# Block with attention, state-space and mLSTM mixing, then a gated feed-forward

A Trainium2 kernel in raw Bass, and a series of changes to it. Each change is traced through the code, then its result is given.

The sync engine streams the weights unit by unit into the three slots of `wraw`. The scalar engine copies each unit into `whi`, and the vector engine, or the Pool engine for `POOL_UNITS`, writes the remainder into `wlo`, so that the tensor engine can multiply with split operands. Units 0 to 23 cover the twelve column groups of `w_in`, units 24 to 31 cover `w_out`, and the later ones serve the feed-forward steps. Between units the scalar, vector and tensor engines each run a list of jobs keyed by slot, which carry the convolutions, the state-space scan, the mLSTM and the attention through shared PSUM banks. Semaphores such as `unit_done`, `hi_done`, `lo_done` and `lo_pool` order the slots, and the semaphores that the jobs raise order the rest.

## The inputs

The reference program's inputs, by name, type and shape:

~~~text
x: float32 [1, 256, 1024]
norm1_w: float32 [1, 1024]
w_in: float32 [1, 1024, 6168]
q_norm_w: float32 [1, 64]
k_norm_w: float32 [1, 64]
ssm_conv_w: float32 [1, 4, 1536]
ssm_conv_b: float32 [1, 1536]
ssm_dt_bias: float32 [1, 16]
ssm_a_log: float32 [1, 16]
ssm_d: float32 [1, 16]
ssm_norm_w: float32 [1, 1024]
mlstm_conv_w: float32 [1, 4, 1024]
mlstm_conv_b: float32 [1, 1024]
mlstm_i_bias: float32 [1, 4]
mlstm_f_bias: float32 [1, 4]
mlstm_norm_w: float32 [1, 512]
w_out: float32 [1, 2048, 1024]
norm2_w: float32 [1, 1024]
ffn_w_up: float32 [1, 1024, 5632]
ffn_conv_w: float32 [1, 3, 2816]
ffn_conv_b: float32 [1, 2816]
ffn_w_down: float32 [1, 2816, 1024]
~~~

## The kernel

This version passes the check below. Parts that the changes do not touch are left out, as marked.

~~~python
from contextlib import ExitStack
import concourse.bass as bass
from concourse import mybir
F32 = mybir.dt.float32
F32R = mybir.dt.float32r
ACT = mybir.ActivationFunctionType
ALU = mybir.AluOpType
AX = mybir.AxisListType
P = 128
EPS = 1e-6
NEG = -1e30
def build(nc, A, out):
    _, T, D = A["x"].shape
    NT = T // P
    KD = D // P
    AW, DH = D // 2, 64
    AH = AW // DH
    SW = D
    SH, NG = SW // 64, 2
    MW = D // 2
    MH = MW // P
    FH = A["ffn_w_down"].shape[1]
    FC = FH // P
    FJ = FC // 2
    GC = 512
    SCALE_A = DH ** -0.5
    SCALE_M = float(P) ** -0.5
    VA = 132
    assert (T, D, SH, AH, MH) == (256, 1024, 16, 8, 4) and FC % 2 == 0 and FJ % 2 == 1
    o_z = 3 * AW
    o_xbc = o_z + SW
    o_dt = o_xbc + SW + 2 * NG * P
    o_mqk = o_dt + SH
    o_mv = o_mqk + 2 * MW
    o_mo = o_mv + MW
    o_if = o_mo + MW
    w_in, w_out = A["w_in"][0], A["w_out"][0]
    w_up, w_down = A["ffn_w_up"][0], A["ffn_w_down"][0]
    GROUPS = [o_xbc, o_xbc + GC, o_xbc + 2 * GC, o_mqk, o_mqk + GC, o_mv, 0, AW, o_mo, 2 * AW, o_z, o_z + GC]
    NCONV = 5
    G_MV, G_AQ, G_AK, G_MO, G_AV, G_Z = 5, 6, 7, 8, 9, 10
    OUT_PAIRS = [0, 12, 14, 2, 4, 6, 8, 10]
    U_OUT = 2 * len(GROUPS)
    U_FFN = U_OUT + len(OUT_PAIRS)
    SPLIT_LAST = range(21, 24)
    POOL_UNITS = (4, 6, 8, 10, 12)
    NR = 3
    with ExitStack() as ctx:
        def sb(name, shape, dt=F32):
            return ctx.enter_context(nc.sbuf_tensor(name, shape, dt))
        def sem(name):
            return ctx.enter_context(nc.semaphore(name))
        x_sb = sb("x_sb", [P, NT, D])
        wraw = sb("wraw", [P, NR, 2048])
        whi = sb("whi", [P, NR, 2048], F32R)
        wlo = sb("wlo", [P, NR, 2048], F32R)
        hT_hi = sb("hT_hi", [P, KD, T], F32R)
        hT_lo = sb("hT_lo", [P, KD, T], F32R)
# ... lines 59 to 121 left out
        pj = [ctx.enter_context(nc.psum_tensor(f"pj{i}", [P, 1024], F32)) for i in range(2)]
        mx = [ctx.enter_context(nc.psum_tensor(f"mx{i}", [P, 1024], F32)) for i in range(2)]
# ... lines 124 to 126 left out
        def four_of(ap):
            return ap.rearrange("p (b h) e -> p b h e", b=2)[:, :, :, 0:P + 1]
        C_DT, C_LD, C_DTE, C_EL = (0, 16), (32, 48), 64, 80
        C_G, C_ENM, C_WI = (96, 100), (104, 108), 112
# ... lines 131 to 147 left out
        def in_unit(u):
            g, half = divmod(u, 2)
            return w_in[half * 512:half * 512 + 512, GROUPS[g]:GROUPS[g] + GC].rearrange("(k p) n -> p k n", p=P)
        def out_unit(i):
            return w_out[OUT_PAIRS[i] * P:(OUT_PAIRS[i] + 2) * P, :].rearrange("(k p) n -> p k n", p=P)
        def up_unit(j, half, first_col):
            return w_up[half * 512:half * 512 + 512, bass.ds(j * 256 + first_col, 256)].rearrange("(k p) n -> p k n", p=P)
        def down_unit(j):
            return w_down[bass.ds(j * 256, 256), :].rearrange("(k p) n -> p k n", p=P)
        def step_unit(i, c):
            return i * 3 + (U_FFN + 2 + c)
        def step_slot(c):
            return (U_FFN + 2 + c) % NR
# ... lines 161 to 167 left out
        def step_landed(i, c):
            return i * (16 if c == 2 else 32) + landed(U_FFN + 2 + c)
        def up_count(i):
            return U_FFN + 2 if isinstance(i, int) and i == 0 else i * 3 + (U_FFN + 1)
# ... lines 172 to 177 left out
        def lo_ready(eng, u):
            if isinstance(u, int) and u in POOL_UNITS:
                eng.wait_ge(s.lo_pool, POOL_UNITS.index(u) + 1)
            elif isinstance(u, int):
                eng.wait_ge(s.lo_done, u + 1 - sum(v < u for v in POOL_UNITS))
            else:
                eng.wait_ge(s.lo_done, u + (1 - len(POOL_UNITS)))
        @block.sync
        def _(sp):
            def slot_free(u):
                if not isinstance(u, int) or u >= NR:
                    lo_ready(sp, u - NR)
            def dst(slot, k):
                return wraw[:, slot, :].rearrange("p (k n) -> p k n", k=k)
            def load_rows(name, row):
                view = "d k (c p) -> (d k c) p" if name.endswith("conv_w") else "d (c p) -> (d c) p"
                src = A[name].rearrange(view, p=P)
                return sp.dma_start(prow1[row:row + src.shape[0], :], src)
# ... lines 196 to 224 left out
            def load_up(u, slot, j, half):
                slot_free(u)
                d = dst(slot, 4)
                sp.dma_start(d[:, :, 0:256], up_unit(j, half, 0)).then_inc(wdma[slot], 16)
                sp.dma_start(d[:, :, 256:512], up_unit(j, half, FH)).then_inc(wdma[slot], 16)
            def load_down(u, slot, j):
                slot_free(u)
                sp.dma_start(dst(slot, 2), down_unit(j)).then_inc(wdma[slot], 16)
# ... lines 233 to 246 left out
        NCONST = 10
# ... lines 248 to 250 left out
            def const(ins):
                n[0] += 1
                ins.then_inc(s.consts, 1)
                pool.wait_ge(s.consts, n[0])
# ... lines 255 to 268 left out
            def split(u):
                pool.wait_ge(s.hi_done, u + 1)
                nc.gpsimd.tensor_tensor(wlo[:, u % NR, :], wraw[:, u % NR, :], whi[:, u % NR, :].bitcast(F32),
                                        ALU.subtract).then_inc(s.lo_pool, 1)
# ... lines 273 to 291 left out
        def _(act):
            def split(u, slot=None, count=None):
                if slot is None:
                    slot, count = u % NR, landed(u)
                act.wait_ge(wdma[slot], count)
                if not isinstance(u, int) or u >= NR:
                    act.wait_ge(s.unit_done, u - NR + 1)
                nc.scalar.copy(whi[:, slot, :], wraw[:, slot, :]).then_inc(s.hi_done, 1)
            def row_norm(ready, ssq, ms, rt, col, between=None):
                for t in range(NT):
                    if t and between:
                        split(between)
                    act.wait_ge(*ready[t])
                    nc.scalar.activation(junk, x_sb[:, t, :], ACT.Square,
                                         accum_out=stat[:, col + t:col + t + 1]).then_inc(ssq, 1)
                    act.wait_ge(ms, t + 1)
                    r = stat[:, col + 2 + t:col + 3 + t]
                    nc.scalar.activation(r, r, ACT.Sqrt).then_inc(rt, 1)
            def transposed_hi(ps_sem, hi_sem, dst, pcol, banks):
                for b in range(banks):
                    act.wait_ge(ps_sem, b + 1)
                    for i in range(2):
                        c = 2 * b + i
                        nc.scalar.activation(dst[:, c, :], bank[b][:, i * T:(i + 1) * T], ACT.Copy,
                                             scale=par[:, pcol + c:pcol + c + 1]).then_inc(hi_sem, 1)
            def group_computed(g):
                act.wait_ge(s.unit_done, 2 * g + 2)
            def conv_params(g, b, i, tap):
                c = (g - 3 if g >= 3 else g) * 4 + 2 * b + i
                return (p_mcw + 8 * tap + c, p_mcb + c) if g >= 3 else (p_scw + 12 * tap + c, p_scb + c)
# ... lines 322 to 330 left out
            def conv_act(g, b):
                act.wait_ge(s.conv_done, 2 * g + b + 1)
                c = (g - 3 if g >= 3 else g) * 4 + 2 * b
                nc.scalar.activation((mqkT if g >= 3 else xbcT)[:, c:c + 2, :], acc[:, b, :, :], ACT.Silu).then_inc(s.conv_act, 1)
            def rows_softplus():
                act.wait_ge(s.rows_abs, 1)
# ... lines 337 to 355 left out
            def bc_copy():
                act.wait_ge(s.bc_ps, 2)
                nc.scalar.copy(cb_b[:, :], bank[0]).then_inc(s.bc_copied, 1)
                nc.scalar.copy(btok[:, :, :].rearrange("p g n -> p (g n)"), bank[1][:, 0:NG * P]).then_inc(s.bc_copied, 1)
            def st_copy():
                act.wait_ge(s.st_ps, 1)
                nc.scalar.copy(st_b[:, :], mx[1][:, :]).then_inc(s.st_copied, 1)
# ... lines 363 to 370 left out
            def mv_copy():
                group_computed(G_MV)
                nc.scalar.copy(vaug[:, :, :, 0:P],
                               pj[G_MV % 2][:, :].rearrange("p (c h d) -> p c h d", c=NT, h=MH)).then_inc(s.mv_ready, 1)
            def cst_copy():
                act.wait_ge(s.cst_ps, 1)
                nc.scalar.copy(four_of(Cst), four).then_inc(s.cst_copied, 1)
            def nu0_copy():
                act.wait_ge(s.num0_ps, 1)
                nc.scalar.copy(four_of(nu[:, 0, :, :]), four).then_inc(s.nu_part, 1)
            def rows_split():
                act.wait_ge(s.rows_mx, 1)
                nc.scalar.copy(ld_hi[:, :], ld[:, :]).then_inc(s.rows_hi, 1)
                nc.scalar.copy(mrow_hi[:, :], mrow[:, :]).then_inc(s.rows_hi, 1)
            def qk_square(g):
                group_computed(g)
                nc.scalar.activation(qk_rows[:, g - G_AQ, :], pj[g % 2][:, :], ACT.Square).then_inc(s.qk_sq, 1)
            def qk_root(i):
                act.wait_ge(s.qk_ms, i + 1)
                r = sums2[:, i, :]
                nc.scalar.activation(r, r, ACT.Sqrt).then_inc(s.qk_rt, 1)
            def qk_evac(i):
                act.wait_ge(s.qkT_ps, i + 1)
                nc.scalar.activation(qkT[:, 4 * i:4 * i + 4, :], mx[0][:, :].rearrange("p (c t) -> p c t", c=4), ACT.Copy,
                                     scale=par[:, p_qn + i:p_qn + i + 1]).then_inc(s.qk_normed, 1)
            def av_copy():
                group_computed(G_AV)
                nc.scalar.copy(v_att, pj[G_AV % 2][:, :].rearrange("p (c n) -> p c n", c=NT)).then_inc(s.av_ready, 1)
            def mo_evac():
                group_computed(G_MO)
                nc.scalar.activation(so, pj[G_MO % 2][:, :].rearrange("p (c n) -> p c n", c=NT), ACT.Sigmoid).then_inc(s.mo_ready, 1)
            def z_evac(i):
                group_computed(G_Z + i)
                nc.scalar.activation(sz[:, :, i * GC:(i + 1) * GC],
                                     pj[(G_Z + i) % 2][:, :].rearrange("p (c n) -> p c n", c=NT), ACT.Silu).then_inc(s.z_ready, 1)
            def p_exp(h):
                act.wait_ge(s.p_masked, h + 1)
                for t, (a, b) in enumerate(((0, P), (P, 384))):
                    nc.scalar.activation(pr[:, h % 5, a:b], pr[:, h % 5, a:b], ACT.Exp, scale=SCALE_A,
                                         bias=sums[:, h, 2 + t:3 + t], accum_out=sums[:, h, 4 + t:5 + t]).then_inc(s.p_exp, 1)
            def pT_copy(h):
                act.wait_ge(s.pT_ps, h + 1)
                if h >= 4:
                    act.wait_ge(s.o_ps, h - 3)
                nc.scalar.copy(pT[:, h % 4, :], bank[2][:, 0:384]).then_inc(s.pT_copied, 1)
            def att_hi(r):
                act.wait_ge(s.o_ps, 2 * r + 2)
                nc.scalar.copy(mixT_hi[:, r, :], bank[3][:, 0:T]).then_inc(s.att_hi, 1)
            def m_norm(c):
                act.wait_ge(s.h_ready, c + 1)
                nc.scalar.activation(junk[:, c * 512:(c + 1) * 512].rearrange("p (h d) -> p h d", h=MH),
# ... lines 422 to 424 left out
            def y_norm():
                for c in range(NT):
                    act.wait_ge(s.yg_ready, c + 1)
                    if c:
                        act.wait_ge(s.yg_ssq, NG * c)
                    for g in range(NG):
                        nc.scalar.activation(junk[:, g * GC:(g + 1) * GC], xn[:, c, g * GC:(g + 1) * GC], ACT.Square,
                                             accum_out=stat[:, 16 + 2 * c + g:17 + 2 * c + g]).then_inc(s.yg_ssq, 1)
                act.wait_ge(s.yg_ms, 1)
                nc.scalar.activation(stat[:, 20:24], stat[:, 20:24], ACT.Sqrt).then_inc(s.yg_rt, 1)
            jobs, first_jobs = {}, {}
            def at(slot, job, *args):
                (first_jobs if slot in SPLIT_LAST else jobs).setdefault(slot, []).append((job, args))
            def first_at(slot, job, *args):
                first_jobs.setdefault(slot, []).insert(0, (job, args))
            at(0, rows_softplus)
            for g in range(NCONV):
                for b in range(2):
                    at(2 * g + 2, conv_base, g, b)
            for g in range(NCONV):
                for b in range(2):
                    at(2 * g + 3, conv_act, g, b)
            at(3, rows_exps)
            at(3, rows_split)
            at(5, w_exp)
            at(10, bc_copy)
            at(11, st_copy)
            at(12, mv_copy)
            for j in range(4):
                at(11 + 2 * j, seg_exp, j)
            at(14, qk_square, G_AQ)
            at(15, qk_root, 0)
            at(16, qk_evac, 0)
            at(16, qk_square, G_AK)
            at(17, qk_root, 1)
            at(18, qk_evac, 1)
            at(15, cst_copy)
            at(17, nu0_copy)
            at(18, mo_evac)
            at(19, m_norm, 0)
            at(20, av_copy)
            at(22, z_evac, 0)
            first_at(24, z_evac, 1)
            at(22, pT_copy, 2)
            for r in range(4):
                for h in (2 * r, 2 * r + 1):
                    at((19, 20, 22, 22)[r], p_exp, h)
                if r == 2:
                    at(22, pT_copy, 3)
                    at(22, att_hi, 0)
                if r > 0:
                    first_at(23 + r, att_hi, r)
            at(22, m_norm, 1)
            at(24, transposed_hi, s.mlT_ps, s.mlT_hi, mixT_hi[:, 4:8, :], p_mn, 2)
            for h in (0, 1, 4, 5, 6, 7):
                at(21 + h // 2, pT_copy, h)
            at(25, y_norm)
            at(27, transposed_hi, s.ssmT_ps, s.ssmT_hi, hT_hi, p_sn, 4)
            act.wait_ge(s.consts, 2)
            nc.scalar.copy(one_hot[:, :], ident[0:16, 0:16]).then_inc(s.one_hot_ready, 1)
            row_norm([(s.x_in0, 16), (s.x_in1, 16)], s.ssq1, s.ms1, s.rt1, 0)
            split(0)
            act.wait_ge(s.par_cols, 1)
            transposed_hi(s.hT_ps, s.hi_T, hT_hi, p_n1, 4)
            split(1)
            act.wait_ge(s.small_in, 16 * 8)
            act.wait_ge(s.consts, NCONST)
            nc.scalar.copy(w24hi, w24).then_inc(s.w24_hi, 1)
            for u in range(U_FFN - 1):
                for job, args in first_jobs.get(u, []):
                    job(*args)
                split(u + 2)
                for job, args in jobs.get(u, []):
                    job(*args)
            row_norm([(s.x2_ready, 1), (s.x2_ready, 2)], s.ssq2, s.ms2, s.rt2, 4, U_FFN + 1)
            transposed_hi(s.h2_ps, s.h2_hi, hT_hi, p_n2, 4)
            def gate_base(i, b):
                act.wait_ge(s.unit_done, up_count(i))
                for k in range(2):
                    nc.scalar.activation(acc[:, 0, k, :], pj[b][:, k * T:(k + 1) * T], ACT.Identity,
                                         bias=par[:, bass.ds(i * 2 + (p_fcb + k), 1)],
                                         scale=par[:, bass.ds(i * 2 + (p_fcw + 2 * FC + k), 1)]).then_inc(s.gbase, 1)
            def gate_act(i, first=False):
                act.wait_ge(s.gconv, i + 1)
                if not first:
                    act.wait_ge(s.glo, i)
                nc.scalar.activation(glu, acc[:, 0, :, :], ACT.Gelu).then_inc(s.gact, 1)
            def gate_hi(i, b):
                act.wait_ge(s.gprod, i + 1)
                nc.scalar.copy(gT_hi[:, b, :, :], glu).then_inc(s.ghi, 1)
            def step(i, b, first=False, last=False):
# ... lines 516 to 519 left out
                if last:
                    split(step_unit(FJ - 1, 0))
                else:
                    for c in range(2):
                        split(step_unit(i + 1, c), step_slot(c), step_landed(i + 1, c))
# ... lines 525 to 531 left out
        def _(dve):
            n = [0]
            def mark(ins):
                n[0] += 1
                ins.then_inc(s.vec, 1)
            def settled():
                dve.wait_ge(s.vec, n[0])
            def link(ins):
                mark(ins)
                settled()
            def heads(ap, k):
                return ap.unsqueeze(2).to_broadcast([P, ap.shape[1], k])
            def split(u, slot=None):
                if isinstance(u, int) and u in POOL_UNITS:
                    return
                if slot is None:
                    slot = u % NR
                dve.wait_ge(s.hi_done, u + 1)
                nc.vector.tensor_tensor(wlo[:, slot, :], wraw[:, slot, :], whi[:, slot, :].bitcast(F32),
                                        ALU.subtract).then_inc(s.lo_done, 1)
            def row_norm(ssq, ms, rt, rows, col, before=None):
                for t in range(NT):
                    if before:
                        before(t)
                    r = stat[:, col + 2 + t:col + 3 + t]
                    dve.wait_ge(ssq, t + 1)
                    nc.vector.tensor_scalar(r, stat[:, col + t:col + t + 1], 1.0 / D, EPS, ALU.mult, ALU.add).then_inc(ms, 1)
                    dve.wait_ge(rt, t + 1)
                    link(nc.vector.reciprocal(r, r))
                    nc.vector.tensor_scalar(xn[:, t, :], x_sb[:, t, :], r, None, ALU.mult).then_inc(rows, 1)
# ... lines 562 to 569 left out
            def norm1_param():
                dve.wait_ge(s.par_T, 1)
                nc.vector.tensor_copy(par[:, 0:8], pj[1][:, 0:8]).then_inc(s.par_cols, 1)
            def params():
                dve.wait_ge(s.par_T, 2)
                nc.vector.tensor_copy(par[:, 8:P + 4 * FC + 2], pj[1][:, 8:P + 4 * FC + 2]).then_inc(s.par_cols, 1)
            def rows_softplus():
# ... lines 577 to 589 left out
                link(nc.vector.scalar_tensor_tensor(out=r_u, in0=r_u, scalar=0.0, in1=r_l, op0=ALU.max, op1=ALU.add))
            def rows_scans():
                dve.wait_ge(s.expa_r, 1)
                link(nc.vector.tensor_scalar(r_dta, r_u[:, 0, :], expa[:, 0:1], -1.0, ALU.mult, ALU.mult))
                for c in range(NT):
                    q = slice(c * P, (c + 1) * P)
                    mark(nc.vector.tensor_tensor_scan(ld[:, q], ones[:, :], r_dta[:, q], 0.0, ALU.mult, ALU.add))
                    mark(nc.vector.tensor_tensor_scan(r_cumf[:, q], ones[0:4, :], r_u[0:4, 1, q], 0.0, ALU.mult, ALU.subtract))
                settled()
                link(nc.vector.tensor_tensor(r_g, r_li, r_cumf, ALU.subtract))
                link(nc.vector.tensor_tensor_scan(mrow[:, 0:P], ones[0:4, :], r_g[:, 0:P], 0.0, ALU.mult, ALU.max))
                link(nc.vector.tensor_tensor(mstart[:, :], r_cumf[:, P - 1:P], mrow[:, P - 1:P], ALU.add))
                link(nc.vector.tensor_tensor_scan(mrow[:, P:T], ones[0:4, :], r_g[:, P:T], mstart[:, 0:1], ALU.mult, ALU.max))
                nc.vector.tensor_tensor(r_enm, r_cumf, mrow[:, :], ALU.add).then_inc(s.rows_mx, 1)
            def rows_dec():
                dve.wait_ge(s.rows_ex, 4)
                nc.vector.tensor_tensor(r_dec[:, 0:P], r_dec[:, 0:P], r_u[:, 0, 0:P], ALU.mult).then_inc(s.rows_sc, 1)
            def rows_split():
                dve.wait_ge(s.rows_hi, 2)
                nc.vector.tensor_tensor(ld_lo[:, :], ld[:, :], ld_hi[:, :].bitcast(F32), ALU.subtract).then_inc(s.rows_lo, 1)
                nc.vector.tensor_tensor(mrow_lo[:, :], mrow[:, :], mrow_hi[:, :].bitcast(F32), ALU.subtract).then_inc(s.rows_lo, 1)
            def cols_copy():
                dve.wait_ge(s.cols_ps, 1)
                nc.vector.tensor_scalar(cols[:, C_LD[0]:C_DTE], bank[0][:, C_LD[0]:C_DTE], -1.0, None, ALU.mult).then_inc(s.cols_ready, 1)
                nc.vector.tensor_copy(cols[:, 0:C_LD[0]], bank[0][:, 0:C_LD[0]]).then_inc(s.cols_ready, 1)
                nc.vector.tensor_copy(cols[:, C_DTE:116], bank[0][:, C_DTE:116]).then_inc(s.cols_ready, 1)
            def conv_taps(g, b):
                dve.wait_ge(s.conv_base, 4 * g + 2 * b + 2)
                for back in (1, 2, 3):
                    for i in range(2):
                        c = (g - 3 if g >= 3 else g) * 4 + 2 * b + i
                        w = (p_mcw + 8 * (3 - back) if g >= 3 else p_scw + 12 * (3 - back)) + c
                        k = 2 * b + i
                        ins = nc.vector.scalar_tensor_tensor(out=acc[:, b, i, back:T], in0=pj[g % 2][:, k * T:(k + 1) * T - back],
                                                             scalar=par[:, w:w + 1], in1=acc[:, b, i, back:T],
                                                             op0=ALU.mult, op1=ALU.add)
                        if back == 3 and i == 1:
                            ins.then_inc(s.conv_done, 1)
                        else:
                            mark(ins)
                    if back < 3:
                        settled()
            def xs_evac(c, half):
                dve.wait_ge(s.xs_ps, 2 * c + half + 1)
                ps = bank[2 * c + half].rearrange("p (h d) -> p h d", h=8)
                cs = slice(half * GC, (half + 1) * GC)
                def of(ap):
                    return ap.rearrange("p (h d) -> p h d", h=8)
                nc.vector.tensor_tensor(of(xn[:, c, cs]), ps, heads(Dbc[:, 8 * half:8 * half + 8], 64), ALU.mult)
                if c == 0:
                    nc.vector.tensor_tensor(of(xw_b[:, cs]), ps, heads(cols[:, C_DTE + 8 * half:C_DTE + 8 * half + 8], 64), ALU.mult)
                d = C_DT[c] + 8 * half
                nc.vector.tensor_tensor(of(xdt[:, c, cs]), ps, heads(cols[:, d:d + 8], 64), ALU.mult).then_inc(s.xs_done, 1)
            def inter_evac():
                dve.wait_ge(s.inter_ps, 1)
                for g in range(NG):
# ... lines 646 to 669 left out
            def sw_evac(c):
                dve.wait_ge(s.sc_ps, c + 1)
                nc.vector.scalar_tensor_tensor(out=sw[:, c, :, :], in0=bank[3].rearrange("p (h t) -> p h t", h=MH),
                                               scalar=SCALE_M, in1=Wm[:, :, c, :], op0=ALU.mult, op1=ALU.mult).then_inc(s.sw_ready, 1)
            def int1_evac():
                dve.wait_ge(s.int1_ps, 1)
                wi = cols[:, C_WI:C_WI + 4].rearrange("p (b h) -> p b h", b=2).unsqueeze(3).to_broadcast([P, 2, 2, P + 1])
                nc.vector.tensor_tensor(four_of(nu[:, 1, :, :]), four, wi, ALU.mult).then_inc(s.int1_done, 1)
            def nu1_evac():
                dve.wait_ge(s.num1_ps, 1)
                dve.wait_ge(s.int1_done, 1)
                nv = four_of(nu[:, 1, :, :])
                nc.vector.tensor_tensor(nv, nv, four, ALU.add).then_inc(s.nu_part, 1)
            def m_rows(c):
                dve.wait_ge(s.nu_part, c + 1)
                den = stat[:, 24 + 4 * c:28 + 4 * c]
# ... lines 686 to 690 left out
                nc.vector.tensor_tensor(nv, nv, heads(den, P), ALU.mult).then_inc(s.h_ready, 1)
            def m_ssq(c):
                dve.wait_ge(s.mnorm_sq, c + 1)
                st = stat[:, 8 + 4 * c:12 + 4 * c]
                link(nc.vector.tensor_reduce(st, junk[:, c * 512:(c + 1) * 512].rearrange("p (h d) -> p h d", h=MH), AX.X, ALU.add))
                nc.vector.tensor_scalar(st, st, 1.0 / P, EPS, ALU.mult, ALU.add).then_inc(s.mnorm_ssq, 1)
            def m_gate(c):
                dve.wait_ge(s.mnorm_rt, c + 1)
                dve.wait_ge(s.mo_ready, 1)
# ... lines 700 to 709 left out
            def qk_scale(i):
# ... lines 711 to 713 left out
                nc.vector.tensor_tensor(qk_rows[:, i, :].rearrange("p (a d) -> p a d", d=DH),
                                        pj[(G_AQ + i) % 2][:, :].rearrange("p (a d) -> p a d", d=DH), heads(r, DH),
                                        ALU.mult).then_inc(s.qk_rows, 1)
            def p_mask(h):
                dve.wait_ge(s.s_ps, h + 1)
                if h >= 5:
# ... lines 720 to 726 left out
                nc.vector.tensor_scalar(sums[:, h, 2:4], sums[:, h, 0:2], -SCALE_A, None, ALU.mult).then_inc(s.p_masked, 1)
            def p_scale(h):
                dve.wait_ge(s.p_exp, 2 * h + 2)
                link(nc.vector.reciprocal(sums[:, h, 6:8], sums[:, h, 4:6]))
                for t, (a, b) in enumerate(((0, P), (P, 384))):
                    p = pr[:, h % 5, a:b]
                    nc.vector.tensor_scalar(p, p, sums[:, h, 6 + t:7 + t], None, ALU.mult).then_inc(s.p_scaled, 1)
            def att_lo(r):
                dve.wait_ge(s.att_hi, r + 1)
                nc.vector.tensor_tensor(mixT_lo[:, r, :], bank[3][:, 0:T], mixT_hi[:, r, :].bitcast(F32),
                                        ALU.subtract).then_inc(s.att_lo, 1)
            def y_gate():
                dve.wait_ge(s.y_added, 4)
                dve.wait_ge(s.z_ready, 2)
                for c in range(NT):
                    nc.vector.tensor_tensor(xn[:, c, :], xn[:, c, :], sz[:, c, :], ALU.mult).then_inc(s.yg_ready, 1)
            def y_scale():
                dve.wait_ge(s.yg_ssq, NT * NG)
                nc.vector.tensor_scalar(stat[:, 20:24], stat[:, 16:20], 1.0 / GC, EPS, ALU.mult, ALU.add).then_inc(s.yg_ms, 1)
                dve.wait_ge(s.yg_rt, 1)
                link(nc.vector.reciprocal(stat[:, 20:24], stat[:, 20:24]))
                for c in range(NT):
                    for g in range(NG):
                        y = xn[:, c, g * GC:(g + 1) * GC]
                        nc.vector.tensor_scalar(y, y, stat[:, 20 + 2 * c + g:21 + 2 * c + g], None, ALU.mult).then_inc(s.ssm_rows, 1)
            jobs, first_jobs = {}, {}
            def at(slot, job, *args):
                (first_jobs if slot in SPLIT_LAST else jobs).setdefault(slot, []).append((job, args))
            def first_at(slot, job, *args):
                first_jobs.setdefault(slot, []).insert(0, (job, args))
            at(0, params)
            at(0, rows_softplus)
            for g in range(NCONV):
                for b in range(2):
                    at(2 * g + 2, conv_taps, g, b)
            at(2, rows_scans)
            at(3, rows_dec)
            at(3, rows_split)
            at(5, cols_copy)
            for c in range(NT):
                for half in range(2):
                    at(7 + 2 * c, xs_evac, c, half)
            at(12, inter_evac)
            for j in range(4):
                at(12 + 2 * j, mt, j)
                at(14 + 2 * j, y_add, j)
            at(13, ktok_evac)
            at(14, sw_evac, 0)
            at(16, sw_evac, 1)
            for i in range(2):
                at(14 + 2 * i, qk_ssq, i)
                at(15 + 2 * i, qk_scale, i)
            at(18, m_rows, 0)
            at(19, m_ssq, 0)
            at(19, int1_evac)
            at(21, nu1_evac)
            at(21, m_rows, 1)
            for r in range(4):
                for job in (p_mask, p_scale):
                    for h in (2 * r, 2 * r + 1):
                        at((19, 20, 22, 22)[r], job, h)
                if r == 2:
                    at(22, att_lo, 0)
                if r > 0:
                    first_at(23 + r, att_lo, r)
            at(21, m_gate, 0)
            at(22, m_ssq, 1)
            at(23, m_gate, 1)
            at(24, transposed_lo, s.mlT_hi, s.mlT_lo, mixT_hi[:, 4:8, :], mixT_lo[:, 4:8, :], p_mn, 2)
            at(24, y_gate)
            at(25, y_scale)
            at(27, transposed_lo, s.ssmT_hi, s.ssmT_lo, hT_hi, hT_lo, p_sn, 4)
            row_norm(s.ssq1, s.ms1, s.rt1, s.xn_rows, 0)
            norm1_param()
            split(0)
            transposed_lo(s.hi_T, s.lo_T, hT_hi, hT_lo, p_n1, 4)
            split(1)
            dve.wait_ge(s.w24_hi, 1)
            nc.vector.tensor_tensor(w24lo, w24, w24hi.bitcast(F32), ALU.subtract).then_inc(s.w24_lo, 1)
            for u in range(U_FFN - 1):
                for job, args in first_jobs.get(u, []):
                    job(*args)
                split(u + 2)
                for job, args in jobs.get(u, []):
                    job(*args)
            def add_mix(t):
                if t == 0:
                    dve.wait_ge(s.x2_ps, 1)
                else:
                    dve.wait_ge(s.unit_done, U_FFN)
                nc.vector.tensor_tensor(x_sb[:, t, :], x_sb[:, t, :], pj[t][:, :], ALU.add).then_inc(s.x2_ready, 1)
                dve.wait_ge(s.x2_ready, t + 1)
            row_norm(s.ssq2, s.ms2, s.rt2, s.x2_rows, 4, add_mix)
            transposed_lo(s.h2_hi, s.h2_lo, hT_hi, hT_lo, p_n2, 4)
            split(U_FFN + 1)
            def gate_taps(i, b):
                dve.wait_ge(s.gbase, i * 2 + 2)
# ... lines 824 to 834 left out
            def gate_mul(i, b):
                dve.wait_ge(s.gact, i + 1)
                nc.vector.tensor_tensor(glu, glu, pj[b][:, 512:1024].rearrange("p (i t) -> p i t", i=2),
                                        ALU.mult).then_inc(s.gprod, 1)
            def gate_lo(i, b):
                dve.wait_ge(s.ghi, i + 1)
                nc.vector.tensor_tensor(gT_lo[:, b, :, :], glu, gT_hi[:, b, :, :].bitcast(F32), ALU.subtract).then_inc(s.glo, 1)
            def step(i, b, first=False, last=False):
# ... lines 843 to 846 left out
                if last:
                    split(step_unit(FJ - 1, 0))
                else:
                    for c in range(2):
                        split(step_unit(i + 1, c), step_slot(c))
# ... lines 852 to 862 left out
        def _(pe):
# ... lines 864 to 900 left out
            def transpose(dst, src, k=P):
                return nc.tensor.transpose(dst, src, ident[0:k, 0:k])
            def mm(dst, a, b, start=True, stop=True):
                return nc.tensor.matmul(dst, a, b, start=start, stop=stop)
            def turn_rows(rows_sem, ps_sem):
                for t in range(NT):
                    pe.wait_ge(rows_sem, t + 1)
                    for c in range(KD):
                        ins = transpose(bank[c // 2][:, (c % 2) * T + t * P:(c % 2) * T + (t + 1) * P], xn[:, t, c * P:(c + 1) * P])
                        if t == NT - 1 and c % 2:
                            ins.then_inc(ps_sem, 1)
            def params_turn():
                pe.wait_ge(s.par_in, 16 * 13)
                transpose(pj[1][:, 0:P], prow1)
                transpose(pj[1][:, P:P + 4 * FC + 2], prow2, 4 * FC + 2).then_inc(s.par_T, 1)
            def small_proj():
# ... lines 917 to 920 left out
                ins.then_inc(s.small_ps, 1)
            def cols_turn():
                pe.wait_ge(s.rows_sc, 1)
                pe.wait_ge(s.rows_ex, 4)
# ... lines 925 to 931 left out
                ins.then_inc(s.cols_ps, 1)
            def m_rows_out():
                pe.wait_ge(s.rows_lo, 2)
                pe.wait_ge(s.one_hot_ready, 1)
# ... lines 936 to 938 left out
                    ins = mm(mx[1][:, h * T:(h + 1) * T], w, mrow_lo[:, :], False, True)
                ins.then_inc(s.mb_ps, 1)
            def xs_turn():
                pe.wait_ge(s.conv_act, 4)
                pe.wait_ge(s.w_exp, MH * NT)
                for c in range(NT):
                    for half in range(2):
                        for i in range(4):
                            ins = transpose(bank[2 * c + half][:, i * P:(i + 1) * P], xbcT[:, 4 * half + i, c * P:(c + 1) * P])
                        ins.then_inc(s.xs_ps, 1)
            def bc():
                pe.wait_ge(s.conv_act, 6)
                pe.wait_ge(s.xs_done, 2)
                for g in range(NG):
                    for c in range(NT):
                        q = slice(c * P, (c + 1) * P)
                        k = 2 * g + c
                        ins = mm(bank[0][:, k * P:(k + 1) * P], xbcT[:, 8 + g, q], xbcT[:, 10 + g, q])
                ins.then_inc(s.bc_ps, 1)
                for g in range(NG):
                    ins = transpose(bank[1][:, g * P:(g + 1) * P], xbcT[:, 8 + g, 0:P])
                ins.then_inc(s.bc_ps, 1)
            def state():
                pe.wait_ge(s.bc_copied, 2)
                pe.wait_ge(s.xs_done, 4)
                for g in range(NG):
                    ins = mm(bank[2 + g], btok[:, g, :], xw_b[:, g * GC:(g + 1) * GC])
                ins.then_inc(s.st_ps, 1)
            def inter():
                pe.wait_ge(s.st_copied, 1)
                for g in range(NG):
                    ins = mm(bank[2 + g], xbcT[:, 10 + g, P:T], Sst[:, g, :])
                ins.then_inc(s.inter_ps, 1)
            def ld_out(j):
                if j == 0:
                    pe.wait_ge(s.bc_copied, 2)
                else:
                    pe.wait_ge(s.seg_exp, 4 * NT * j)
                if j == 3:
# ... lines 978 to 983 left out
            def y_out(j):
                pe.wait_ge(s.mt_ready, NT * (j + 1))
                if j == 0:
                    pe.wait_ge(s.inter_done, 1)
                else:
                    pe.wait_ge(s.y_added, j)
                    pe.wait_ge(*((s.cst_copied, 1), (s.nu_part, 1), (s.int1_done, 1))[j - 1])
# ... lines 991 to 1002 left out
            def scores(c):
                if c == 0:
                    pe.wait_ge(s.ktok_ready, 1)
                else:
                    pe.wait_ge(s.cst_copied, 1)
                q = slice(c * P, (c + 1) * P)
# ... lines 1009 to 1011 left out
            def four_mm(lhs, rhs, signal):
                for h in range(MH):
                    ins = mm(mx[1][:, (h // 2) * 512 + (h % 2) * VA:(h // 2) * 512 + (h % 2) * VA + P + 1], lhs(h), rhs(h))
                ins.then_inc(signal, 1)
# ... lines 1016 to 1020 left out
            def num0():
                pe.wait_ge(s.sw_ready, 2)
                pe.wait_ge(s.y_added, 2)
                four_mm(lambda h: sw[:, 0, h, :], lambda h: vaug[:, 0, h, 0:P + 1], s.num0_ps)
            def int1():
                pe.wait_ge(s.nu_part, 1)
                pe.wait_ge(s.y_added, 3)
                four_mm(lambda h: mqkT[:, h, P:T], lambda h: Cst[:, h, 0:P + 1], s.int1_ps)
            def num1():
                pe.wait_ge(s.int1_done, 1)
                pe.wait_ge(s.y_added, 4)
                four_mm(lambda h: sw[:, 1, h, :], lambda h: vaug[:, 1, h, 0:P + 1], s.num1_ps)
# ... lines 1033 to 1048 left out
            def pT_out(h):
                pe.wait_ge(s.p_scaled, 2 * h + 2)
                if h == 0:
                    pe.wait_ge(s.nu_part, 2)
                else:
                    pe.wait_ge(s.pT_copied, h)
                for i in range(3):
                    ins = transpose(bank[2][:, i * P:(i + 1) * P], pr[:, h % 5, i * P:(i + 1) * P])
                ins.then_inc(s.pT_ps, 1)
            def o_out(h):
                pe.wait_ge(s.pT_copied, h + 1)
                pe.wait_ge(s.av_ready, 1)
                if h >= 2:
                    pe.wait_ge(s.att_lo, h // 2)
                o = bank[3][64 * (h % 2):64 * (h % 2) + 64, :]
                mm(o[:, 0:T], v_att[:, 0, 64 * h:64 * h + 64], pT[:, h % 4, 0:T], True, False)
# ... lines 1065 to 1071 left out
                            ins = transpose(bank[b][:, i * T + c * P:i * T + (c + 1) * P], nu[:, c, 2 * b + i, 0:P])
                    ins.then_inc(s.mlT_ps, 1)
            def ssm_turn():
                pe.wait_ge(s.ssm_rows, NT * NG)
                pe.wait_ge(s.mlT_lo, MH)
                pe.wait_ge(s.att_lo, 4)
                turn_rows(s.ssm_rows, s.ssmT_ps)
            jobs = {}
            def at(slot, job, *args):
                jobs.setdefault(slot, []).append((job, args))
            at(0, params_turn)
            at(0, small_proj)
            at(4, cols_turn)
            at(4, m_rows_out)
            at(6, xs_turn)
            at(9, bc)
            at(10, state)
            at(11, inter)
            for j in range(4):
                at(10 + 2 * j, ld_out, j)
                at(13 + 2 * j, y_out, j)
            at(12, kt)
            at(13, scores, 0)
            at(14, cst)
            at(15, scores, 1)
            at(16, num0)
            at(18, int1)
            at(20, num1)
            at(15, qk_turn, 0)
            at(17, qk_turn, 1)
            for r in range(2):
                at(18 + r, s_out, 2 * r)
                at(18 + r, s_out, 2 * r + 1)
            for r in range(5):
                if r < 4:
                    at(21 + r, pT_out, 2 * r)
                if r == 0:
                    at(21, s_out, 4)
                    at(21, s_out, 5)
                if r > 0:
                    at(21 + r, o_out, 2 * r - 2)
                    at(21 + r, o_out, 2 * r - 1)
                if r < 4:
# ... lines 1115 to 1126 left out
            for u in range(U_OUT):
                g, half = divmod(u, 2)
                if half == 0 and g == 1:
                    pe.wait_ge(s.par_cols, 2)
                if half == 0 and g >= 2:
                    pe.wait_ge(*read_by[g - 2])
                lo_ready(pe, u)
                kind = channels_first if g < NCONV else tokens_first
                if g == 0:
                    channels_first(pj[0], u, half, s.lo_T).then_inc(s.unit_done, 1)
                else:
                    kind(pj[g % 2], u % NR, half).then_inc(s.unit_done, 1)
                for job, args in jobs.get(u, []):
                    job(*args)
            def mix(kc):
                if 4 <= kc < 12:
                    return hT_hi[:, kc - 4, :], hT_lo[:, kc - 4, :]
                c = kc if kc < 4 else kc - 8
                return mixT_hi[:, c, :], mixT_lo[:, c, :]
            def mix_ready(kc):
                if kc < 4:
                    pe.wait_ge(s.att_lo, kc + 1)
                elif kc < 12:
                    pe.wait_ge(s.ssmT_lo, kc - 4 + 1)
                else:
                    pe.wait_ge(s.mlT_lo, kc - 12 + 1)
            for i, kc in enumerate(OUT_PAIRS[:-2]):
# ... lines 1154 to 1182 left out
            def up_half(b, slot, unit, half, turned=None):
                lo_ready(pe, unit)
                channels_first(pj[b], slot, half, turned).then_inc(s.unit_done, 1)
# ... lines 1186 to 1205 left out
_INS = ["x", "norm1_w", "w_in", "q_norm_w", "k_norm_w", "ssm_conv_w", "ssm_conv_b", "ssm_dt_bias", "ssm_a_log", "ssm_d",
        "ssm_norm_w", "mlstm_conv_w", "mlstm_conv_b", "mlstm_i_bias", "mlstm_f_bias", "mlstm_norm_w", "w_out", "norm2_w",
        "ffn_w_up", "ffn_conv_w", "ffn_conv_b", "ffn_w_down"]
def kernel(**inputs):
# ... lines 1210 to 1215 left out
    for name in _INS:
        a = _np.ascontiguousarray(inputs[name])
        arrays[f"in_{name}"] = a
        args[name] = nc.dram_tensor(f"in_{name}", a.shape, _mybir.dt.from_np(a.dtype), kind="ExternalInput").ap()
    shape = inputs["x"].shape
    result = nc.dram_tensor("out_x", shape, _mybir.dt.from_np(_np.dtype("float32")), kind="ExternalOutput").ap()
# ... lines 1222 to 1225 left out
~~~

## The check

Each version is built for the chip and then run in the instruction-level simulator with its race detector on. The run must end, and the outputs must be finite and agree with the reference within bounds. A version can fail by a data race (a PSUM bank conflict among them), a semaphore race, a deadlock, NaN or inf, wrong values, a read of memory that it has not written, or a refusal by the build. The simulator fills memory that was never written with NaN and refuses most reads of bytes that still belong to an earlier tile.

## Change 1, to the kernel above

~~~diff
--- before.py
+++ after.py
@@ -42,7 +42,6 @@
     OUT_PAIRS = [0, 12, 14, 2, 4, 6, 8, 10]
     U_OUT = 2 * len(GROUPS)
     U_FFN = U_OUT + len(OUT_PAIRS)
-    SPLIT_LAST = range(21, 24)
     POOL_UNITS = (4, 6, 8, 10, 12)
     NR = 3
     with ExitStack() as ctx:
@@ -434,9 +433,9 @@
                 nc.scalar.activation(stat[:, 20:24], stat[:, 20:24], ACT.Sqrt).then_inc(s.yg_rt, 1)
             jobs, first_jobs = {}, {}
             def at(slot, job, *args):
-                (first_jobs if slot in SPLIT_LAST else jobs).setdefault(slot, []).append((job, args))
+                jobs.setdefault(slot, []).append((job, args))
             def first_at(slot, job, *args):
-                first_jobs.setdefault(slot, []).insert(0, (job, args))
+                first_jobs.setdefault(slot, []).append((job, args))
             at(0, rows_softplus)
             for g in range(NCONV):
                 for b in range(2):
@@ -463,21 +462,30 @@
             at(18, mo_evac)
             at(19, m_norm, 0)
             at(20, av_copy)
-            at(22, z_evac, 0)
+            for h in (0, 1):
+                at(19, p_exp, h)
+            for h in (2, 3):
+                at(20, p_exp, h)
+            at(21, pT_copy, 0)
+            at(21, pT_copy, 1)
+            at(21, m_norm, 1)
+            first_at(22, z_evac, 0)
+            at(22, pT_copy, 2)
+            at(22, p_exp, 4)
+            at(22, p_exp, 5)
+            at(22, pT_copy, 3)
+            at(22, att_hi, 0)
+            at(23, p_exp, 6)
+            at(23, pT_copy, 4)
+            at(23, p_exp, 7)
+            at(23, pT_copy, 5)
             first_at(24, z_evac, 1)
-            at(22, pT_copy, 2)
-            for r in range(4):
-                for h in (2 * r, 2 * r + 1):
-                    at((19, 20, 22, 22)[r], p_exp, h)
-                if r == 2:
-                    at(22, pT_copy, 3)
-                    at(22, att_hi, 0)
-                if r > 0:
-                    first_at(23 + r, att_hi, r)
-            at(22, m_norm, 1)
+            first_at(24, att_hi, 1)
+            first_at(25, att_hi, 2)
+            first_at(26, att_hi, 3)
             at(24, transposed_hi, s.mlT_ps, s.mlT_hi, mixT_hi[:, 4:8, :], p_mn, 2)
-            for h in (0, 1, 4, 5, 6, 7):
-                at(21 + h // 2, pT_copy, h)
+            at(24, pT_copy, 6)
+            at(24, pT_copy, 7)
             at(25, y_norm)
             at(27, transposed_hi, s.ssmT_ps, s.ssmT_hi, hT_hi, p_sn, 4)
             act.wait_ge(s.consts, 2)
@@ -751,9 +759,9 @@
                         nc.vector.tensor_scalar(y, y, stat[:, 20 + 2 * c + g:21 + 2 * c + g], None, ALU.mult).then_inc(s.ssm_rows, 1)
             jobs, first_jobs = {}, {}
             def at(slot, job, *args):
-                (first_jobs if slot in SPLIT_LAST else jobs).setdefault(slot, []).append((job, args))
+                jobs.setdefault(slot, []).append((job, args))
             def first_at(slot, job, *args):
-                first_jobs.setdefault(slot, []).insert(0, (job, args))
+                first_jobs.setdefault(slot, []).append((job, args))
             at(0, params)
             at(0, rows_softplus)
             for g in range(NCONV):
@@ -779,19 +787,25 @@
             at(18, m_rows, 0)
             at(19, m_ssq, 0)
             at(19, int1_evac)
-            at(21, nu1_evac)
-            at(21, m_rows, 1)
-            for r in range(4):
+            for r in range(2):
                 for job in (p_mask, p_scale):
-                    for h in (2 * r, 2 * r + 1):
-                        at((19, 20, 22, 22)[r], job, h)
-                if r == 2:
-                    at(22, att_lo, 0)
-                if r > 0:
-                    first_at(23 + r, att_lo, r)
+                    at(19 + r, job, 2 * r)
+                    at(19 + r, job, 2 * r + 1)
+            first_at(21, nu1_evac)
+            first_at(21, m_rows, 1)
             at(21, m_gate, 0)
-            at(22, m_ssq, 1)
-            at(23, m_gate, 1)
+            at(21, m_ssq, 1)
+            first_at(22, p_mask, 4)
+            first_at(22, p_mask, 5)
+            at(22, p_scale, 4)
+            at(22, p_scale, 5)
+            at(22, att_lo, 0)
+            at(22, m_gate, 1)
+            for job in (p_mask, p_scale):
+                at(22, job, 6)
+                at(22, job, 7)
+            for r in (1, 2, 3):
+                first_at(23 + r, att_lo, r)
             at(24, transposed_lo, s.mlT_hi, s.mlT_lo, mixT_hi[:, 4:8, :], mixT_lo[:, 4:8, :], p_mn, 2)
             at(24, y_gate)
             at(25, y_scale)
~~~

The change drops SPLIT_LAST and gives each scalar and vector job of slots 19 to 26 an explicit place before or after its slot's split. Two things are to be checked: whether slot 23's p_exp(6), pT_copy(4), p_exp(7), pT_copy(5) can each be served without waiting on a later one, and whether each split in slots 21 to 24 can run before the jobs now behind it.

`p_exp(6)` waits for `p_masked` 7. On the vector engine `p_mask(6)` stands behind `p_scale(5)`, `att_lo(0)` and `m_gate(1)`, which are fed by `p_exp(5)` and `att_hi(0)` of scalar slot 22 and `m_norm(1)` of slot 21. `pT_copy(4)` needs `pT_out(4)`, which asks for `p_scaled` 10 and `pT_copied` 4, both from slot 22 work. `p_exp(7)` needs `p_mask(7)`, which stands ahead of `p_scale(6)`. `pT_copy(5)` needs `pT_out(5)`, with `p_scaled` 12 and `pT_copied` 5, the latter from `pT_copy(4)`. Each is served by something earlier.

Scalar splits 23 to 26 wait for `unit_done` 21 to 24. Units 20 and 21 precede all the transposes of `pr`. Before unit 22 those transposes need `pT_copy(0)`, and before unit 23 `pT_copy(2)`; these copies stand ahead of `split(25)` and `split(26)`.

Vector splits 23 to 26 wait for `hi_done` 24 to 27. The scalar `split(24)` stands behind `m_norm(1)`, whose `m_ssq(1)` is in vector slot 21, and `split(26)` behind `att_hi(1)`, ahead of nothing it needs. No circle forms.

Verdict: it passes the check.

Result: the version passed the check.

## Change 2, on top of change 1

~~~diff
--- before.py
+++ after.py
@@ -466,19 +466,19 @@
                 at(19, p_exp, h)
             for h in (2, 3):
                 at(20, p_exp, h)
+            at(21, m_norm, 1)
             at(21, pT_copy, 0)
             at(21, pT_copy, 1)
-            at(21, m_norm, 1)
             first_at(22, z_evac, 0)
             at(22, pT_copy, 2)
             at(22, p_exp, 4)
             at(22, p_exp, 5)
             at(22, pT_copy, 3)
             at(22, att_hi, 0)
-            at(23, p_exp, 6)
-            at(23, pT_copy, 4)
-            at(23, p_exp, 7)
-            at(23, pT_copy, 5)
+            at(22, p_exp, 6)
+            at(22, p_exp, 7)
+            first_at(23, pT_copy, 4)
+            first_at(23, pT_copy, 5)
             first_at(24, z_evac, 1)
             first_at(24, att_hi, 1)
             first_at(25, att_hi, 2)
@@ -800,10 +800,10 @@
             at(22, p_scale, 4)
             at(22, p_scale, 5)
             at(22, att_lo, 0)
-            at(22, m_gate, 1)
             for job in (p_mask, p_scale):
                 at(22, job, 6)
                 at(22, job, 7)
+            at(22, m_gate, 1)
             for r in (1, 2, 3):
                 first_at(23 + r, att_lo, r)
             at(24, transposed_lo, s.mlT_hi, s.mlT_lo, mixT_hi[:, 4:8, :], mixT_lo[:, 4:8, :], p_mn, 2)
~~~

The change moves m_norm(1) ahead of pT_copy(0), p_exp(6) and p_exp(7) into slot 22, pT_copy(4) and pT_copy(5) ahead of slot 23's split, and m_gate(1) behind p_scale(7). Two things are to be checked: whether m_norm(1) can get h_ready and mnorm_ssq before pT_copy(0) runs, and whether pT_ps can reach 6 before the scalar engine's split(25).

`h_ready` reaches 2 in `m_rows(1)`, which runs with `nu1_evac` ahead of the vector engine's split in slot 21. Their waits lead back to `num0`, `int1` and `num1`, at tensor slots 16, 18 and 20, before any `pT_out`. `m_ssq(1)` follows `split(23)` and `m_gate(0)`. That split waits for `hi_done` 24, given by the scalar `split(23)` ahead of `m_norm(1)`, and `m_gate(0)` waits for `m_norm(0)` and `mo_evac` of slots 19 and 18. So `m_norm(1)` gets both counts with `pT_copy(0)` still behind it.

`pT_out(4)` waits for `p_scaled` 10 and `pT_copied` 4, and `pT_out(5)` for 12 and 5. `p_scale(4)` and `p_scale(5)` stand in vector slot 22 and need `hi_done` 25 and `p_exp` 10 and 12, all from scalar slot 22. The copies counted are `pT_copy(3)` and `pT_copy(4)`, ahead of `pT_copy(5)`. Unit 23 itself waits for `split(23)` of both engines, not for `split(25)`.

`p_exp(6)` and `p_exp(7)` need `p_mask` 6 and 7, behind `att_lo(0)`, whose `att_hi(0)` precedes them. `m_gate(1)` now follows `p_scale(7)`, which needs `p_exp` 16 from slot 22. So `pT_ps` reaches 6 without `split(25)`.

Verdict: it passes the check.

Result: the version passed the check.

## Change 3, on top of change 1

~~~diff
--- before.py
+++ after.py
@@ -475,8 +475,8 @@
             at(22, p_exp, 5)
             at(22, pT_copy, 3)
             at(22, att_hi, 0)
+            at(23, pT_copy, 4)
             at(23, p_exp, 6)
-            at(23, pT_copy, 4)
             at(23, p_exp, 7)
             at(23, pT_copy, 5)
             first_at(24, z_evac, 1)
@@ -498,13 +498,13 @@
             act.wait_ge(s.small_in, 16 * 8)
             act.wait_ge(s.consts, NCONST)
             nc.scalar.copy(w24hi, w24).then_inc(s.w24_hi, 1)
-            for u in range(U_FFN - 1):
+            for u in range(U_FFN):
                 for job, args in first_jobs.get(u, []):
                     job(*args)
                 split(u + 2)
                 for job, args in jobs.get(u, []):
                     job(*args)
-            row_norm([(s.x2_ready, 1), (s.x2_ready, 2)], s.ssq2, s.ms2, s.rt2, 4, U_FFN + 1)
+            row_norm([(s.x2_ready, 1), (s.x2_ready, 2)], s.ssq2, s.ms2, s.rt2, 4)
             transposed_hi(s.h2_ps, s.h2_hi, hT_hi, p_n2, 4)
             def gate_base(i, b):
                 act.wait_ge(s.unit_done, up_count(i))
@@ -550,8 +550,6 @@
             def heads(ap, k):
                 return ap.unsqueeze(2).to_broadcast([P, ap.shape[1], k])
             def split(u, slot=None):
-                if isinstance(u, int) and u in POOL_UNITS:
-                    return
                 if slot is None:
                     slot = u % NR
                 dve.wait_ge(s.hi_done, u + 1)
~~~

The change puts pT_copy(4) ahead of p_exp(6), moves the scalar engine's split(U_FFN + 1) from row_norm into the unit loop, and removes the vector split's early return for POOL_UNITS. Two things are to be checked: whether unit_done can reach that split's threshold before row_norm starts, and whether each unit's wlo slot has one writer and lo_done counts as lo_ready expects.

At u = 31 the scalar engine's `split(33)` waits for `unit_done` 31, that is, for unit 30. Both engines split unit 30 in their slot 28, so its operands ask nothing of `row_norm`. `pT_copy(4)` ahead of `p_exp(6)` asks for `pT_out(4)`, whose waits are `p_scaled` 10 and `pT_copied` 4, both from slot 22. These moves are not what decides.

Unit 4 is in `POOL_UNITS`, and its slot is 4 % 3 = 1. The Pool engine's `split` waits for `hi_done` 5, writes `wlo[:, u % NR, :]` and raises `lo_pool`, the count that `lo_ready` reads for unit 4. With the early return gone, the vector engine runs `split(4)` in slot 2, waits for the same `hi_done` 5 and writes the same `wlo` slot 1. One increment releases both, and neither waits for the other, so two unordered engines write one buffer.

`lo_done` is wrong too. For unit 5 `lo_ready` asks for 5, which the vector engine now reaches with unit 4, before it has written unit 5. The double write of unit 4 precedes it.

Verdict: it fails with a data race.

Result: the version failed with a data race.

~~~text
RaceCondition: Single-core race (core 0)
WRITE(wlo) without proper synchronization with prior op WRITE(wlo) which is DVE instruction #31, but this WRITE is only synchronized with DVE instructions through #26.
Prior Instruction I-877 : DVE TensorTensor wait:S[hi_done]>=5 out=[dt.float32r@wlo_set+2048:[[6144, 128], [1, 2048]]] in=[dt.float32@wraw_set+2048:[[6144, 128], [1, 2048]], dt.float32@whi_set+2048:[[6144, 128], [1, 2048]]] op=AluOpType.subtract  update:S[lo_done]++1
Current Instruction I-228 :  PL TensorTensor wait:S[hi_done]>=5 out=[dt.float32r@wlo_set+2048:[[6144, 128], [1, 2048]]] in=[dt.float32@wraw_set+2048:[[6144, 128], [1, 2048]], dt.float32@whi_set+2048:[[6144, 128], [1, 2048]]] op=AluOpType.subtract  update:S[lo_pool]++1
~~~

## Change 4, on top of change 1

~~~diff
--- before.py
+++ after.py
@@ -475,8 +475,8 @@
             at(22, p_exp, 5)
             at(22, pT_copy, 3)
             at(22, att_hi, 0)
+            at(23, pT_copy, 4)
             at(23, p_exp, 6)
-            at(23, pT_copy, 4)
             at(23, p_exp, 7)
             at(23, pT_copy, 5)
             first_at(24, z_evac, 1)
@@ -974,7 +974,6 @@
                 ins.then_inc(s.bc_ps, 1)
             def state():
                 pe.wait_ge(s.bc_copied, 2)
-                pe.wait_ge(s.xs_done, 4)
                 for g in range(NG):
                     ins = mm(bank[2 + g], btok[:, g, :], xw_b[:, g * GC:(g + 1) * GC])
                 ins.then_inc(s.st_ps, 1)
@@ -1095,12 +1094,12 @@
                 jobs.setdefault(slot, []).append((job, args))
             at(0, params_turn)
             at(0, small_proj)
-            at(4, cols_turn)
-            at(4, m_rows_out)
+            at(2, cols_turn)
+            at(2, m_rows_out)
             at(6, xs_turn)
-            at(9, bc)
-            at(10, state)
-            at(11, inter)
+            at(8, bc)
+            at(9, state)
+            at(10, inter)
             for j in range(4):
                 at(10 + 2 * j, ld_out, j)
                 at(13 + 2 * j, y_out, j)
@@ -1113,7 +1112,7 @@
             at(20, num1)
             at(15, qk_turn, 0)
             at(17, qk_turn, 1)
-            for r in range(2):
+            for r in range(3):
                 at(18 + r, s_out, 2 * r)
                 at(18 + r, s_out, 2 * r + 1)
             for r in range(5):
~~~

The change puts pT_copy(4) ahead of p_exp(6), drops state's xs_done wait, moves cols_turn, m_rows_out, bc, state and inter to earlier slots, and extends the s_out loop to range(3). Two things are to be checked: whether xs_evac has finished reading bank[2] and bank[3] before state writes them, and whether s_out runs once per head, so that s_ps matches p_mask's waits.

`xs_turn` fills `bank[2 * c + half]`, so the c = 1 blocks lie in `bank[2]` and `bank[3]`. The vector engine reads them in slot 9, in `xs_evac(1, 0)` and `xs_evac(1, 1)`, which raise `xs_done` to 3 and 4. `state` writes `bank[2 + g]` and now waits only for `bc_copied` 2. That count comes from the scalar `bc_copy`, which waits for `bc_ps` 2, and `bc` waits for `xs_done` 2. Those two increments belong to `xs_evac(0, 0)` and `xs_evac(0, 1)`, which read banks 0 and 1.

The chain into `state` therefore stops short of `xs_evac(1, 0)`. Its last multiplication, into `xdt`, can still read `bank[2]` when the first matmul of `state` writes it. The Trainium skill's page on PSUM says that two engines on one bank and quadrant collide and a colliding read returns wrong data.

`s_out` is a second fault. `range(3)` adds heads 4 and 5 at slot 20, and `at(21, s_out, 4)` and `at(21, s_out, 5)` remain, so both run twice and `s_ps` no longer matches `p_mask`. That lies eleven slots after `state`.

Verdict: it fails with a data race.

Result: the version failed with a data race.

~~~text
PsumBankConflict: PSUM bank conflict (core 0): PE WRITE(mx1) and the earlier DVE READ(mx1) both use PSUM bank 6, partitions 0-31, and nothing orders them: the earlier instruction is DVE instruction #106 and engine PE is only synchronized with DVE instructions through #103. Two engines may not access one 2048-byte PSUM bank within the same 32-partition quadrant at the same time, reads included and whether or not their bytes overlap (here partitions 0-127 on DVE and 0-127 on PE): the bank is one single-ported RAM per partition and the hardware does not arbitrate. On trn2 the NEFF runs to completion and NRT reports TRAINIUM_NC_ERROR_TYPE_PSUM_COLLISION (NRT_EXEC_COMPLETED_WITH_ERR, code 1004), a colliding read can return corrupted data and a colliding Activation or DVE write is mostly dropped; measured for every pairing of a PE write, an Activation read or write and a DVE read or write in one block, clean across quadrants and across banks. Order the two with a semaphore wait, or put them on different banks. (neuron-cc's scheduler fences such pairs, in a pass concourse does not run; Tile serializes the accesses to each PSUM bank.)
[cut]
~~~

## Change 5, on top of change 1

~~~diff
--- before.py
+++ after.py
@@ -470,14 +470,14 @@
             at(21, pT_copy, 1)
             at(21, m_norm, 1)
             first_at(22, z_evac, 0)
-            at(22, pT_copy, 2)
+            first_at(22, pT_copy, 2)
             at(22, p_exp, 4)
             at(22, p_exp, 5)
             at(22, pT_copy, 3)
             at(22, att_hi, 0)
             at(23, p_exp, 6)
+            at(23, p_exp, 7)
             at(23, pT_copy, 4)
-            at(23, p_exp, 7)
             at(23, pT_copy, 5)
             first_at(24, z_evac, 1)
             first_at(24, att_hi, 1)
~~~

The change moves pT_copy(2) ahead of the split in slot 22 and p_exp(7) ahead of pT_copy(4) in slot 23, both on the scalar engine. Two things are to be checked: whether pT_out(2) can signal pT_ps without needing the split(24) now behind pT_copy(2), and whether p_masked can reach 8 without needing pT_copy(4).

`pT_copy(2)` waits for `pT_ps` 3, from `pT_out(2)` in tensor slot 22. That job waits for `p_scaled` 6 and `pT_copied` 2. `p_scale(2)` supplies the first in vector slot 20, and `pT_copy(1)` the second in scalar slot 21. Unit 22 goes before it on the tensor engine and needs the low half of unit 22, split by both engines in slot 20. Unit 24 is multiplied only later, so `split(24)` behind `pT_copy(2)` is not needed for it. `z_evac(0)`, first in the slot, waits for `unit_done` 22, that is, unit 21.

For `p_masked` 8, vector slot 22 runs `p_mask` 4 and 5, `split(24)`, `p_scale` 4 and 5, `att_lo(0)` and `m_gate(1)` before `p_mask` 6 and 7. `split(24)` waits for `hi_done` 25, the two scales for `p_exp` 10 and 12, and `att_lo(0)` for `att_hi` 1, all from scalar slot 22. `m_gate(1)` waits for `m_norm(1)` of slot 21. `p_mask(7)` refills `pr` slot 2, which `pT_out(2)` has read before `pT_copy(2)`. None of this asks for `pT_copy(4)`, which stands in slot 23, and in the first kernel `p_exp(7)` already precedes `pT_copy(4)`, so it may here too.

Verdict: it passes the check.

Result: the version passed the check.

## Change 6, on top of change 5

~~~diff
--- before.py
+++ after.py
@@ -476,8 +476,8 @@
             at(22, pT_copy, 3)
             at(22, att_hi, 0)
             at(23, p_exp, 6)
+            at(23, pT_copy, 4)
             at(23, p_exp, 7)
-            at(23, pT_copy, 4)
             at(23, pT_copy, 5)
             first_at(24, z_evac, 1)
             first_at(24, att_hi, 1)
@@ -800,10 +800,11 @@
             at(22, p_scale, 4)
             at(22, p_scale, 5)
             at(22, att_lo, 0)
+            at(22, p_mask, 6)
+            at(22, p_mask, 7)
             at(22, m_gate, 1)
-            for job in (p_mask, p_scale):
-                at(22, job, 6)
-                at(22, job, 7)
+            at(22, p_scale, 6)
+            at(22, p_scale, 7)
             for r in (1, 2, 3):
                 first_at(23 + r, att_lo, r)
             at(24, transposed_lo, s.mlT_hi, s.mlT_lo, mixT_hi[:, 4:8, :], mixT_lo[:, 4:8, :], p_mn, 2)
~~~

The change puts pT_copy(4) between p_exp(6) and p_exp(7) on the scalar engine, and on the vector engine moves p_mask(6) and p_mask(7) ahead of m_gate(1), leaving their p_scale calls after it. Two things are to be checked: whether pT_out(4) can signal pT_ps without needing p_exp(7), and whether each pr slot has been read by pT_out before p_mask(6) and p_mask(7) overwrite it.

`pT_out(4)` has two waits, `p_scaled` 10 and `pT_copied` 4. Each `p_scale` raises `p_scaled` by 2, so `p_scale(4)` completes the 10; it stands ahead of `p_mask(6)` in vector slot 22 and waits for `p_exp` 10, from `p_exp(4)`. `pT_copy(3)` gives the fourth copy in scalar slot 22. Unit 23 before it waits for `lo_done` 23 + 1 - 5 = 19, from the vector engine's `split(23)` in slot 21. `p_exp(7)` adds the 15th and 16th counts of `p_exp`, which none of these asks for.

`p_mask(6)` and `p_mask(7)` refill `pr` slots 6 % 5 = 1 and 7 % 5 = 2, last read by `pT_out(1)` and `pT_out(2)`. Both masks follow `att_lo(0)`, which waits for `att_hi` 1. On the scalar engine `att_hi(0)` is behind `pT_copy(3)`, which waits for `pT_ps` 4. That increment sits on the last transpose of `pT_out(3)`, and the Trainium skill's page on TensorE says matmuls complete in program order. Heads 0 to 3 have then been read, so both slots are free. `m_gate(1)` still precedes `p_scale(6)` and waits for `m_norm(1)` of slot 21 and `mo_evac` of slot 18.

Verdict: it passes the check.

Result: the version passed the check.
